# Two-layer encoder with pooling, memory attention, gated attention and gated feed-forward

A Trainium2 kernel in raw Bass, and a series of changes to it. Each change is traced through the code, then its result is given.

The host code first builds one list, `steps`, and hands out panel, job, accumulator and store numbers through `take`; each engine then walks that list and emits its own part of every step. Weight panels are loaded into four RAW slots, split into a high half in WH and a low half in WL (two slots each), and multiplied on the tensor engine into ACCP, from which the vector engine evacuates them. Most transposes (those of probabilities apart), sums of squares and other small products are numbered jobs that alternate between two halves of MISC. Many buffers share bytes at fixed offsets, such as VT and MKTOK at `o_vt` or L3 and WP at `o_l3`. Only counting semaphores order the engines: raw_loaded, hi_ready, lo_ready and panel_used for panels, misc_done and misc_free for jobs, and others for squares, stores and splits.

## The inputs

The reference program's inputs, by name, type and shape:

~~~text
x_prompt: float32 [1, 512, 1024]
x_sample: float32 [1, 64, 1024]
state_pool: float32 [1, 1, 15, 512]
cache_fox_k: float32 [1, 256, 8, 64]
cache_fox_v: float32 [1, 256, 8, 64]
cache_fox_logf: float32 [1, 256, 8]
cache_mem_k: float32 [2, 1, 256, 4, 128]
cache_mem_v: float32 [2, 1, 256, 4, 128]
mem_prompt: float32 [1, 256, 1024]
g_mix: float32 [2, 1024]
w_in: float32 [2, 1024, 1024]
w_out: float32 [2, 1024, 1024]
q_norm_mem: float32 [2, 128]
g_mem: float32 [2, 1024]
w_mem_kv: float32 [2, 1024, 1024]
k_norm_mem: float32 [2, 128]
w_pool: float32 [1, 4, 128, 128]
pool_scale: float32 [1, 512]
q_norm_fox: float32 [1, 64]
g_kv: float32 [1024]
w_kv: float32 [1024, 1032]
k_norm_fox: float32 [64]
b_f: float32 [8]
g_ffn: float32 [2, 1024]
w_gu: float32 [2, 1024, 5632]
w_down: float32 [2, 2816, 1024]
~~~

## The kernel

This version passes the check below. Parts that the changes do not touch are left out, as marked.

~~~python
from contextlib import ExitStack
import numpy as np
import concourse.bass as bass
from concourse import mybir
F32 = mybir.dt.float32
F32R = mybir.dt.float32r
BF16 = mybir.dt.bfloat16
ACT = mybir.ActivationFunctionType
ALU = mybir.AluOpType
AX = mybir.AxisListType
P = 128
EPS = 1e-6
WINDOWS = (2, 4, 8, 16)
NEG = -1.0e38
RAW_SLOTS = 4
SPLIT_SLOTS = 2
def at(base, per=0, i=0):
    if isinstance(i, int) or per == 0:
        return base + (per * i if per else 0)
    return i * per + base
class Step:
    def __init__(self, kind=None, p=None, g=None, view=None, ncol=None, moving=None, evac=None, c=None,
# ... lines 23 to 70 left out
def encoder_kernel(nc, ins, outs):
    x_prompt, x_sample = ins["x_prompt"], ins["x_sample"]
    D = x_prompt.shape[2]
    L = x_prompt.shape[1]
    LS = x_sample.shape[1]
    T = L + LS
    KC = D // P
    DEPTH = ins["w_in"].shape[0]
    FF = ins["w_down"].shape[1]
    FC = FF // P
    MT_TOK = ins["mem_prompt"].shape[1]
    MK = MT_TOK // P
    HIST = ins["state_pool"].shape[2]
    PAST = ins["cache_fox_k"].shape[1]
    PK = PAST // P
    FH = ins["cache_fox_k"].shape[2]
    FD = ins["cache_fox_k"].shape[3]
    W2 = D // 2
    HC = W2 // P
    HALF = T // 2
    TT = L // P
    NT = TT + 1
    assert L % P == 0 and LS == 64 and DEPTH == 2 and HC == 4 and FD == 64 and FC % 2 == 0
    assert TT == 4 and MK == 2 and PK == 2 and HALF <= 512
    SUB = [(FC + 3 - s) // 4 for s in range(4)]
    SUB0 = [sum(SUB[:s]) for s in range(4)]
    assert sum(SUB) == FC and max(SUB) <= KC
    steps = []
    count = {"panel": 0, "acc": 0, "job": 0, "sq": 0, "xs": 0, "ys": 0, "unit": 0, "normed": 0, "store": 0,
             "zero": 0, "win": 0, "r": 0, "h": 0, "rm": 0, "msq": 0, "pool": 0, "bank": 0}
    panel_shape = []
    units_before, sq_of_norm, branch_bank = {}, {}, {}
    def take(what, n=1):
        count[what] += n
        if what == "job":
            for m in range(count["job"] - n, count["job"]):
                units_before[m] = count["unit"]
        return count[what] - n
    def add(kind, **f):
        s = Step(kind=kind, **f)
        steps.append(s)
        return s
    def panel(view, nk, ncol=P):
        p = take("panel")
        panel_shape.append((nk, ncol))
        return p
    def group(view, ncol, moving, evac, **f):
        p = panel(view, KC, ncol)
        g = take("acc")
        add("group", p=p, g=g, view=view, ncol=ncol, moving=moving, **f)
        add("evac", p=p, g=g, evac=evac, **f)
        return g
    def square(buf, c, g, width):
        return add("square", s=take("sq"), buf=buf, c=c, g=g, width=width).s
    def norm(s, buf, c, gain, width, block):
        n = add("norm", s=s, m=take("job"), n=take("normed"), buf=buf, c=c, gain=gain,
                width=width, block=block, layer=layer).n
        sq_of_norm[n] = s
        return n
    def turn(name, **f):
        return add("turn", name=name, m=take("job"), **f).m
    def store(name, **f):
        return add("store", name=name, o=take("store"), **f).o
    def resid(layer, which, nsub, pbase):
        f = dict(units=count["unit"], layer=layer, which=which, nsub=nsub, p=pbase, g=take("acc", KC), o=count["store"],
# ... lines 136 to 143 left out
    def colsof(w, n0, n1):
        return lambda: w[:, :, n0:n1]
# ... lines 146 to 151 left out
    def attend(layer, branches):
# ... lines 153 to 175 left out
        before = dict(jobs=count["job"], s=count["sq"], g=count["acc"])
        lag = lambda n, by: twos[n - by] if 0 <= n - by < len(twos) else None
        for n in range(len(twos) + 4):
            new, scaled, turned, valued, closed = (lag(n, by) for by in range(5))
            if closed and closed.last:
                add("branch_hi", two=closed)
            if new:
                add("scores", two=new, m=before["jobs"], s=before["s"], g=before["g"])
            if closed and closed.last:
                add("branch_lo", two=closed)
            if scaled:
                add("scale_probs", two=scaled)
            for e in range(2):
                if new:
                    add("exp", r=new.rows[e])
                if turned:
                    add("turn_probs", r=turned.rows[e], first=turned.first and e == 0, g=before["g"])
            if valued:
                add("values", two=valued, g=before["g"])
    xsq_of = {}
    for layer in range(DEPTH):
        fill, pend = [], []
        def spread(n):
            for _ in range(min(n, len(fill))):
                fill.pop(0)()
        def normed_head(kind, c, g, width, then=None):
            def squares(turn_):
                s = square(kind, c, g, width)
# ... lines 204 to 207 left out
        def step_group(n, make):
            make()
            for z in [z for z in pend if z[0] <= n and z[2] != "sq"]:
                pend.remove(z)
                z[1](n)
            while norms:
                done = norms.pop(0)()
                if thens:
                    f = thens.pop(0)
                    if f is not None:
                        pend.append((n + 1, f(done), "turn"))
            for z in [z for z in pend if z[0] <= n + 1 and z[2] == "sq"][:1]:
                pend.remove(z)
                z[1](n + 1)
# ... lines 222 to 234 left out
        def mem_split(c):
            return lambda: add("mem_split", layer=layer, c=c, s=take("msq"), jobs=marks["memt", layer])
# ... lines 237 to 240 left out
            def make(n=n, c=c, kind=kind):
                g = group(colsof(w_in[layer], c * P, (c + 1) * P), P, "x", kind, c=c % HC,
                          first=n == 0, xs=layer * 2 * KC, layer=layer)
                if n == 0:
                    rjob[0] = take("job")
                    steps.insert(len(steps) - 1, Step(kind="r", m=rjob[0], r=take("r"), s=xsq_of[layer], layer=layer))
                    marks["r"] = steps[-2] if layer == 0 else None
                if n == 1:
                    steps[-2].r = marks["r"]
                if kind == "u":
                    def windows(turn_):
                        pn = take("pool")
                        add("windows", c=c, n=pn, g=count["acc"], o=take("win", c + 4))
                        def product_(turn_):
                            add("pool", c=c, m=take("job"), y=take("ys"), n=pn)
                        pend.append((turn_ + 1, product_, "pool"))
                    pend.append((n + 1, windows, "win"))
                else:
                    pend.append((n + 2, normed_head(kind, c % HC, g, T, None), "sq"))
# ... lines 260 to 268 left out
                fill.append(lambda: add("load_caches", layer=layer, m=marks["memt", layer], mh=(layer + 1) * KC))
                fill.append(lambda: add("rm", m=take("job"), r=take("rm")))
                if layer == 1:
                    fill += [lambda c_=c_: add("split_kv", c=c_, ys=take("ys")) for c_ in range(KC)]
            if n >= 1:
                spread(2 if layer == 0 else 3)
        for c in [c_ for k in range(HC) for c_ in (k, HC + k)]:
            kind = "mk" if c < HC else "mv"
            def make(c=c, kind=kind):
                g = group(colsof(w_mem[layer], c * P, (c + 1) * P), P, "m", kind, c=c % HC,
                          first=c == 0, xs=layer * KC, layer=layer)
                if kind == "mk":
                    pend.append((now + 1, normed_head("mk", c, g, MT_TOK,
                                                      lambda n_: lambda turn_: turn("mk", c=c, n=n_, layer=layer)), "sq"))
                else:
                    pend.append((now + 1, lambda turn_: turn("mv", c=c % HC, g=g, layer=layer), "turn"))
# ... lines 285 to 291 left out
            turn("cmk", layer=layer)
            while pend:
                step_group(now, lambda: None)
                now += 1
            store("mem", layer=layer, m=count["job"])
        else:
            for c in [2 * HC] + [c_ for k in range(HC) for c_ in (k, HC + k)]:
                kind = "fk" if c < HC else ("fv" if c < 2 * HC else "gate")
                ncol = P if c < 2 * HC else FH
                def make(c=c, kind=kind, ncol=ncol):
                    spread(len(fill))
                    g = group(colsof(w_kv, c * P, c * P + ncol), ncol, "y", kind, c=c % HC,
                              first=kind == "gate", xs=0, layer=layer)
                    def stored(n_):
                        def turned(turn_):
                            m = turn("fk", c=c, n=n_)
                            store("fk", c=c, m=m)
                        return turned
                    if kind == "fk":
                        pend.append((now + 1, normed_head("fk", c, g, T, stored), "sq"))
                    elif kind == "fv":
                        pend.append((now + 1, lambda turn_: turn("fv", c=c % HC, g=g), "turn"))
                    else:
                        def gates(turn_):
                            turn("gate", g=g)
                            add("log_sigmoid", m=count["job"])
                            store("logf")
                            turn("cfk")
                            turn("cmk", layer=layer)
                            pend.append((turn_ + 2, lambda t_: add("cumsum", m=take("job")), "cumsum"))
                        pend.append((now + 1, gates, "turn"))
                step_group(now, make)
                now += 1
                if c == HC:
                    store("mem", layer=layer, m=count["job"])
            while pend:
                step_group(now, lambda: None)
                now += 1
            store("fv", m=count["job"])
        attend(layer, [("mem", range(HC))] if layer == 0 else [("mem", range(HC)), ("fox", range(FH))])
# ... lines 332 to 347 left out
    NPANEL = count["panel"]
    GATE_STEPS = 8
    F_STEPS = 7
    DVE_CONSTS = 6 + sum(w - 1 for w in WINDOWS)
    base = 16640
    ctx = ExitStack()
    with ctx:
        def place(name, shape, dt, offset):
            return nc.alloc_sbuf_tensor_at(name, shape, dt, offset=offset)
        XB = KC * T * 4
# ... lines 358 to 365 left out
        X = place("X", [P, KC, T], F32, o_x)
        XH = place("XH", [P, KC, T], F32R, o_xh)
        XL = place("XL", [P, KC, T], F32R, o_xh + XB)
        HH = place("HH", [P, FC, T], F32R, o_hh)
        HL = place("HL", [P, FC, T], F32R, o_hl)
        RAW = place("RAW", [P, RAW_SLOTS, KC, P], F32, o_raw)
        WH = place("WH", [P, SPLIT_SLOTS, KC, P], F32R, o_wh)
        WL = place("WL", [P, SPLIT_SLOTS, KC, P], F32R, o_wl)
        top = [o_e]
        def small(name, shape, dt):
            size = 2 if dt == BF16 else 4
            for n in shape[1:]:
                size *= n
            size = (size + 31) // 32 * 32
            t = place(name, shape, dt, top[0])
            top[0] += size
            assert top[0] <= 229344, name
            return t
        R = small("R", [P, T], F32)
        RM = small("RM", [P, MT_TOK], F32)
        SQ = small("SQ", [P, 2, T], F32)
        ACC = small("ACC", [P, T], F32)
        TG = small("TG", [P, T], F32)
        TU = small("TU", [P, T], F32)
        TGU = [TG, TU]
        MSQ = [slice(0, MT_TOK), slice(MT_TOK, 2 * MT_TOK)]
        IDENT = small("IDENT", [P, P], F32)
        ONES = small("ONES", [P, P], F32)
        BLK = small("BLK", [P, P], F32)
        IDB = small("IDB", [P, P], BF16)
        MASK = small("MASK", [P, P], BF16)
        NVEC = 8 * 7 + 4 + HC + 2
        VROW = small("VROW", [NVEC, P], F32)
        VEC = small("VEC", [P, NVEC], F32)
        GQ = small("GQ", [P, 4], F32)
        BF = small("BF", [FH, 1], F32)
        EPSC = small("EPSC", [P, 2], F32)
        INVC = small("INVC", [P, HC, 16], F32)
        STAT = small("STAT", [P, 3, 4], F32)
        FP = small("FP", [96, L + PAST + LS], BF16)
        NFP = small("NFP", [96, L + PAST + LS], BF16)
        CL = small("CL", [P, PK, FH], F32)
        G_MIX, G_FFN, G_KV, G_MEM = 0, 16, 32, 40
        QN_M, KN_M, PSC, QN_F, KN_F = 56, 58, 60, 64, 65
        a0 = o_hh + XB
        b0 = o_hl + XB
        c0 = o_xh
        MB = KC * MT_TOK * 4
        MH = place("MH", [P, KC, MT_TOK], F32R, a0)
        ML = place("ML", [P, KC, MT_TOK], F32R, b0)
        MTR = place("MTR", [P, KC, MT_TOK], F32, a0 + MB)
        MRAW = place("MRAW", [P, MK, D], F32, b0 + MB)
        UW = HIST + L + HIST + LS
        U = place("U", [P, HC, UW], F32, a0 + 2 * MB)
        FQ = place("FQ", [P, HC, T], F32, a0 + 2 * MB)
        o_l3 = a0 + 2 * MB + HC * UW * 4
        L3 = place("L3", [P, NT + PK, 96], F32, o_l3)
        WP = place("WP", [P, HC, P], F32, o_l3)
        TRI = place("TRI", [P, L], F32, o_l3 + (NT + PK) * 96 * 4)
        assert o_l3 + (NT + PK) * 96 * 4 + L * 4 <= o_hl
        ZQ = place("ZQ", [P, HC, T], F32, b0 + 2 * MB)
        o_cfv = b0 + 2 * MB + HC * T * 4
        CFV = place("CFV", [P, PK, W2], F32, o_cfv)
        HRAW = place("HRAW", [HIST, W2], F32, o_cfv)
        SEL = place("SEL", [96, FH, P], BF16, o_cfv + PK * W2 * 4)
        assert o_cfv + PK * W2 * 4 + FH * P * 2 <= o_raw
        PR = place("PR", [P, 6, 512], F32, a0)
        FT = place("FT", [96, L + PAST + LS], F32, a0)
        PT = place("PT", [P, 4, 512], F32, b0)
        STG = [place("STG0", [P, NT, P], F32, b0 + MB + 4096), place("STG1", [P, NT, P], F32, a0 + MB + 4096)]
        CMK = place("CMK", [P, MK, W2], F32, a0 + MB)
        CFK = place("CFK", [P, PK, W2], F32, a0 + MB + 4096)
        PST = place("PST", [HIST, 2, W2], F32, a0 + MB + 4096)
        CMV = place("CMV", [P, MK, W2], F32, b0 + MB)
        XR = place("XR", [P, TT, D], F32, o_hh)
        XRS = place("XRS", [LS, D], F32, o_hl)
        FK = place("FK", [P, HC, T], F32, c0)
        PW = place("PW", [P, 2, UW], F32, o_hl + XB // 2)
        o_vt = c0 + HC * T * 4
        VT = place("VT", [P, NT, W2], F32, o_vt)
        MKTOK = place("MKTOK", [P, MK, W2], F32, o_vt)
        PD = place("PD", [P, 2, T], F32, o_hh + XB // 2)
        o_c1 = o_vt + NT * W2 * 4
        CFKT = place("CFKT", [P, HC, PAST], F32, o_c1)
        MKT = place("MKT", [P, HC, MT_TOK], F32, o_c1 + 4096)
        MV = place("MV", [P, MK, W2], F32, o_c1 + 8192)
        CMKT = place("CMKT", [P, HC, MT_TOK], F32, o_c1 + 12288)
        YST = [place(f"YST{k}", [P, NT, P], F32, c0 + k * NT * P * 4) for k in range(2)]
        assert o_c1 + 16384 <= o_hh
        LG = small("LG", [P, 6, NT, FH], F32)
        ACCP = ctx.enter_context(nc.psum_tensor("ACCP", [P, 2, 2, 512], F32))
        MISC = ctx.enter_context(nc.psum_tensor("MISC", [P, 2, 2, 512], F32))
        def sem(name):
            return ctx.enter_context(nc.semaphore(name))
        raw_loaded = [sem(f"raw_loaded{i}") for i in range(RAW_SLOTS)]
        hi_ready, lo_ready = sem("hi_ready"), sem("lo_ready")
        panel_used, acc_free = sem("panel_used"), sem("acc_free")
        misc_done, misc_free = sem("misc_done"), sem("misc_free")
        sq_ready, sq_free = sem("sq_ready"), sem("sq_free")
        msq_ready, msq_free = sem("msq_ready"), sem("msq_free")
        half_taken = sem("half_taken")
        xh_ready, xl_ready = sem("xh_ready"), sem("xl_ready")
        yh_ready, yl_ready = sem("yh_ready"), sem("yl_ready")
        mh_ready, ml_ready = sem("mh_ready"), sem("ml_ready")
        r_ready, rm_ready = sem("r_ready"), sem("rm_ready")
        ln_done = sem("ln_done")
# ... lines 472 to 493 left out
        block = ctx.enter_context(nc.Block())
        def halves(w):
            return [(0, w)] if w <= 512 and w != T else [(0, HALF), (HALF, T)]
        def moving_of(kind):
# ... lines 498 to 506 left out
        BUF = {"q": ZQ, "fq": FQ, "mk": MKT, "fk": FK}
# ... lines 508 to 513 left out
        def evac(s, dve, v):
            dve.wait_ge(panel_used, s.p + 1)
            ps = ACCP[:, s.g % 2]
            if s.evac in ("mk", "mv"):
                dve.wait_ge(rm_ready, s.layer + 1)
                dst = MKT[:, s.c] if s.evac == "mk" else TGU[s.c % 2][:, 0:MT_TOK]
                v.tensor_tensor(dst, ps[:, 0, 0:MT_TOK], RM[:], ALU.mult).then_inc(acc_free, 1)
                return
            dve.wait_ge(r_ready, 2 * s.layer + 1)
            if s.evac == "u":
                for dst, b, lo, hi, r0 in ((HIST, 0, 0, HALF, 0), (HIST + HALF, 1, 0, L - HALF, HALF),
                                           (2 * HIST + L, 1, L - HALF, HALF, L)):
                    v.tensor_tensor(U[:, s.c, dst:dst + hi - lo], ps[:, b, lo:hi], R[:, r0:r0 + hi - lo], ALU.mult)\
                        .then_inc(acc_free if r0 == L else half_taken, 1)
                return
            if s.evac == "gate":
                for b, (lo, hi) in enumerate(halves(T)):
                    v.tensor_tensor(TG[0:FH, lo:hi], ps[0:FH, b, 0:hi - lo], R[0:FH, lo:hi], ALU.mult).then_inc(f_evac, 1)
                dve.wait_ge(f_evac, 2)
                dve.wait_ge(clf_loaded, 32)
                v.tensor_scalar(TG[0:FH], TG[0:FH], BF[:, 0:1], None, ALU.add).then_inc(acc_free, 1)
                return
            dst = {"q": ZQ[:, s.c], "fq": FQ[:, s.c], "fk": FK[:, s.c], "fv": TGU[s.c % 2][:]}[s.evac]
            for b, (lo, hi) in enumerate(halves(T)):
                v.tensor_tensor(dst[:, lo:hi], ps[:, b, 0:hi - lo], R[:, lo:hi], ALU.mult)\
                    .then_inc(acc_free if b else half_taken, 1)
        def windows(s, dve, v):
            w = WINDOWS[s.c]
            done = s.o
            dve.wait_ge(acc_free, s.g)
            dve.wait_ge(misc_free, marks["hist"] + 1)
            dve.wait_ge(pads_ready, 1)
            dve.wait_ge(consts_dve, DVE_CONSTS)
            sums = U[:, s.c]
            for n in range(s.c + 1):
                lo = 2 ** (n + 1) - 1
                if done:
                    dve.wait_ge(window_done, done)
                v.tensor_tensor(PW[:, n % 2, lo:UW], sums[:, lo:UW], sums[:, lo - 2 ** n:UW - 2 ** n], ALU.add).then_inc(window_done, 1)
                done += 1
                sums = PW[:, n % 2]
            if s.n >= 2:
                dve.wait_ge(yl_pooled, s.n - 1)
            dve.wait_ge(window_done, done)
            d, u = PD[:, s.n % 2], U[:, s.c]
            q0, s0 = HIST, 2 * HIST + L
            v.scalar_tensor_tensor(d[:, w - 1:L], sums[:, q0 + w - 1:q0 + L], 1.0 / w, u[:, q0 + w - 1:q0 + L], ALU.mult, ALU.subtract).then_inc(window_done, 1)
            v.scalar_tensor_tensor(d[:, L:T], sums[:, s0:s0 + LS], 1.0 / w, u[:, s0:s0 + LS], ALU.mult, ALU.subtract).then_inc(window_done, 1)
            v.tensor_tensor(d[:, 0:w - 1], sums[:, q0:q0 + w - 1], INVC[:, s.c, 0:w - 1], ALU.mult).then_inc(window_done, 1)
            dve.wait_ge(window_done, done + 3)
            v.tensor_tensor(d[:, 0:w - 1], d[:, 0:w - 1], u[:, q0:q0 + w - 1], ALU.subtract).then_inc(pooled_in, 1)
# ... lines 565 to 576 left out
        VECTORS = [(G_MIX, G_MIX + 16, ins["g_mix"].rearrange("l (k p) -> (l k) p", p=P)),
# ... lines 578 to 583 left out
        def _(sp):
            def load(p, src, per=0, i=0):
                nk, ncol = panel_shape[p]
                src = src if not callable(src) else src()
                if p >= RAW_SLOTS:
                    sp.wait_ge(lo_ready, at(p - RAW_SLOTS + 1, per, i))
                sp.dma_start(RAW[:, p % RAW_SLOTS, 0:nk, 0:ncol], src).then_inc(raw_loaded[p % RAW_SLOTS], 16)
            for tt in range(TT):
                sp.dma_start(XR[:, tt], x_prompt[0, tt * P:(tt + 1) * P]).then_inc(xin_loaded[tt], 16)
                if tt == 0:
                    sp.dma_start(XRS[:], x_sample[0]).then_inc(xin_loaded[TT], 16)
            for n0, n1, src in VECTORS[4:]:
                sp.dma_start(VROW[n0:n1], src).then_inc(vec_loaded, 16)
            for e in range(2):
                sp.dma_start(VROW[QN_F:QN_F + 1, e * FD:(e + 1) * FD], ins["q_norm_fox"]).then_inc(vec_loaded, 16)
                sp.dma_start(VROW[KN_F:KN_F + 1, e * FD:(e + 1) * FD], ins["k_norm_fox"].rearrange("(a d) -> a d", a=1)).then_inc(vec_loaded, 16)
            load(0, next(s for s in steps if s.p == 0 and s.kind == "group").view)
            sp.wait_ge(xin_loaded[TT - 1], 16)
            for s in steps:
                if s.kind == "group":
                    if s.p:
                        load(s.p, s.view)
                elif s.kind == "resid" and s.which == "out":
                    with sp.Fori(0, KC // 4) as i:
                        cols = [sp.snap(i * (4 * P) + k * P) for k in range(4)]
                        for k in range(4):
                            load(s.p + k, w_out[s.layer][:, :, bass.ds(cols[k], P)], 4, i)
                elif s.kind == "resid":
                    with sp.Fori(0, KC) as i:
                        col = sp.snap(i * P)
                        for k in range(4):
                            load(s.p + k, w_down[s.layer][:, SUB0[k]:SUB0[k] + SUB[k], bass.ds(col, P)], 4, i)
                    if s.final:
                        sp.wait_ge(misc_free, s.m + KC)
                        sp.dma_start(outs["y_prompt"][0].rearrange("(t p) d -> p t d", p=P)[:, :, D - P:D],
                                     YST[1][:, 0:TT]).then_inc(y_last_stored, 16)
                elif s.kind == "up":
                    with sp.Fori(0, FC // 2) as i:
                        cols = [sp.snap(i * (2 * P) + (k // 2) * P + (k % 2) * FF) for k in range(4)]
                        for k in range(4):
                            load(s.p + k, w_gu[s.layer][:, :, bass.ds(cols[k], P)], 4, i)
# ... lines 625 to 708 left out
        def _(act):
# ... lines 710 to 722 left out
            for s in steps:
# ... lines 724 to 727 left out
                elif s.kind == "turn":
# ... lines 729 to 739 left out
                    elif s.name == "mem":
                        src = ps[:, :, :].rearrange("p b (k t) -> p (b k) t", t=P)
                        a.activation(MTR[:, :, s.t * P:(s.t + 1) * P], src, ACT.Copy).then_inc(misc_free, 1)
                    elif s.name == "hist":
                        src = ps[:, 0, 0:HC * 16].rearrange("p (k t) -> p k t", t=16)[:, :, 0:HIST]
                        a.activation(U[:, :, HIST + L:2 * HIST + L], src, ACT.Copy).then_inc(misc_free, 1)
                    elif s.name == "mk":
                        a.activation(MKTOK[:, :, s.c * P:(s.c + 1) * P],
                                     ps[:, 0, 0:MT_TOK].rearrange("p (t c) -> p t c", c=P), ACT.Copy).then_inc(misc_free, 1)
                    elif s.name == "mv":
                        a.activation(MV[:, :, s.c * P:(s.c + 1) * P],
                                     ps[:, 0, 0:MT_TOK].rearrange("p (t c) -> p t c", c=P), ACT.Copy).then_inc(misc_free, 1)
                    elif s.name in ("cmk", "cfk"):
                        dst = CMKT if s.name == "cmk" else CFKT
# ... lines 754 to 767 left out
                    elif s.name == "gate":
                        act.wait_ge(consts_dve, DVE_CONSTS)
                        a.activation(LG[:, 1, 0:TT], ps[:, 0, 0:TT * FH].rearrange("p (t h) -> p t h", h=FH), ACT.Copy).then_inc(ln_done, 1)
                        a.activation(LG[0:LS, 1, TT], ps[0:LS, 0, TT * FH:NT * FH], ACT.Copy).then_inc(misc_free, 1)
                elif s.kind == "square":
# ... lines 773 to 775 left out
                    else:
                        act.wait_ge(misc_free, NT + 1)
                        src = X[:, s.c]
                    if s.s >= 2:
                        act.wait_ge(sq_free, s.s - 1)
                    a.activation(SQ[:, s.s % 2, 0:s.width], src, ACT.Square).then_inc(sq_ready, 1)
                elif s.kind == "split_x0":
                    act.wait_ge(misc_free, NT + 1)
                    a.activation(XH[:, s.c], X[:, s.c], ACT.Copy, scale=VEC[:, G_MIX + s.c:G_MIX + s.c + 1]).then_inc(xh_ready, 1)
                elif s.kind == "split_kv":
                    a.activation(HH[:, s.c], X[:, s.c], ACT.Copy, scale=VEC[:, G_KV + s.c:G_KV + s.c + 1]).then_inc(yh_ready, 1)
                elif s.kind == "mem_split":
                    act.wait_ge(misc_free, s.jobs)
                    if s.s >= 2:
                        act.wait_ge(msq_free, s.s - 1)
                    a.activation(TU[:, MSQ[s.s % 2]], MTR[:, s.c], ACT.Square).then_inc(msq_ready, 1)
                    v = G_MEM + KC * s.layer + s.c
                    a.activation(MH[:, s.c], MTR[:, s.c], ACT.Copy, scale=VEC[:, v:v + 1]).then_inc(mh_ready, 1)
                elif s.kind in ("r", "rm"):
                    act.wait_ge(misc_done, s.m + 1)
                    if s.kind == "r":
                        r_scale(act, a, s.m, s.r)
                    else:
                        a.activation(RM[:], MISC[:, s.m % 2, 0, 0:MT_TOK], ACT.Ln, bias=EPSC[:, 0:1], scale=1.0 / D).then_inc(misc_free, 1)
                        act.wait_ge(misc_free, s.m + 1)
                        a.activation(RM[:], RM[:], ACT.Exp, scale=-0.5).then_inc(rm_ready, 1)
                elif s.kind == "norm":
                    act.wait_ge(misc_done, s.m + 1)
                    n = FD if s.block else P
                    hv = halves(s.width)
# ... lines 806 to 808 left out
                    act.wait_ge(misc_free, s.m + 1)
                    a.activation(SQ[:, s.s % 2, 0:s.width], SQ[:, s.s % 2, 0:s.width], ACT.Exp, scale=-0.5).then_inc(inv_ready, 1)
                elif s.kind == "pool":
                    act.wait_ge(misc_done, s.m + 1)
                    scale = VEC[:, PSC + s.c:PSC + s.c + 1]
                    for k, (lo, hi) in enumerate(halves(T)):
                        a.activation(HH[:, s.c, lo:hi], MISC[:, s.m % 2, k, 0:hi - lo], ACT.Copy, scale=scale).then_inc(yh_ready if k else ln_done, 1)
                    for k, (lo, hi) in enumerate(halves(T)):
                        a.activation(PD[:, s.n % 2, lo:hi], MISC[:, s.m % 2, k, 0:hi - lo], ACT.Copy, scale=scale).then_inc(misc_free if k else ln_done, 1)
                elif s.kind == "log_sigmoid":
                    act.wait_ge(gate_steps, 1)
# ... lines 820 to 857 left out
                elif s.kind == "resid":
# ... lines 859 to 875 left out
                    def body(i, last, s=s, gain=gain):
                        nb, ns = s.body, s.nsub
                        for k in range(nb):
# ... lines 879 to 889 left out
                            act.wait_ge(sq_free, at(s.s + k - 1, nb, i))
                            a.activation(SQ[:, (s.s + k) % 2], X[:, n], ACT.Square).then_inc(sq_ready, 1)
                            a.activation(XH[:, n], X[:, n], ACT.Copy, scale=VEC[:, bass.ds(n + gain, 1)]).then_inc(xh_ready, 1)
                    turns = KC // s.body
# ... lines 894 to 904 left out
                elif s.kind == "up":
                    def up_body(i, first, last, s=s):
                        for k in range(4):
                            if last:
# ... lines 909 to 911 left out
                            if first and k == 0:
                                act.wait_ge(misc_done, s.m + 1)
                                r_scale(act, a, s.m, s.r)
                                a.preload_act_table_set("silu_and_others")
                            j = i * 2 + k // 2
                            if k % 2 == 0:
                                act.wait_ge(acc_free, at(s.g + k + 1, 4, i))
                                a.activation(TG[:], TG[:], ACT.Silu).then_inc(silu_done, 1)
                            else:
                                act.wait_ge(h_ready, at(s.j + k // 2 + 1, 2, i))
# ... lines 922 to 924 left out
                        up_body(i, False, False)
                    up_body(FC // 2 - 1, False, True)
                    a.preload_act_table_set("natural_log_exp_and_others")
        @block.vector
        def _(dve):
            v = nc.vector
            v.memset(ONES[:], 1.0).then_inc(consts_dve, 1)
            v.memset(BLK[:], 0.0).then_inc(consts_dve, 1)
            v.memset(EPSC[:], EPS).then_inc(consts_dve, 1)
            v.memset(LG[:], 0.0).then_inc(consts_dve, 1)
            dve.wait_ge(consts_dve, 2)
            v.memset(BLK[0:FD, 0:FD], 1.0).then_inc(consts_dve, 1)
            v.memset(BLK[FD:P, FD:P], 1.0).then_inc(consts_dve, 1)
            for gi, w in enumerate(WINDOWS):
                for t in range(w - 1):
                    v.memset(INVC[:, gi, t:t + 1], 1.0 / (t + 1)).then_inc(consts_dve, 1)
            v.memset(U[:, :, 0:HIST], 0.0).then_inc(pads_ready, 1)
            def split_lo(q, per=0, i=0):
                if q >= NPANEL:
                    return
                nk, ncol = panel_shape[q]
                dve.wait_ge(hi_ready, at(q + 1, per, i))
                v.tensor_tensor(WL[:, q % SPLIT_SLOTS, 0:nk, 0:ncol], RAW[:, q % RAW_SLOTS, 0:nk, 0:ncol],
                                WH[:, q % SPLIT_SLOTS, 0:nk, 0:ncol], ALU.subtract).then_inc(lo_ready, 1)
            def split_lo_x(dst, x, gain, hi):
                return v.scalar_tensor_tensor(dst, x, gain, hi, ALU.mult, ALU.subtract)
            def sum_squares(q, width, first, acc, per=0, i=0):
                dve.wait_ge(sq_ready, at(q + 1, per, i))
                if first:
                    return v.tensor_copy(acc, SQ[:, q % 2, 0:width]).then_inc(sq_free, 1)
                dve.wait_ge(sq_free, at(q, per, i))
                return v.tensor_tensor(acc, acc, SQ[:, q % 2, 0:width], ALU.add).then_inc(sq_free, 1)
            for s in steps:
                if s.kind == "first_panel":
                    split_lo(s.p)
                elif s.kind == "group":
                    split_lo(s.p + 2)
                elif s.kind == "square" and s.g is None:
                    sum_squares(s.s, T, s.c == 0, ACC[:])
                elif s.kind == "split_x0":
                    dve.wait_ge(xh_ready, s.xs + 1)
                    split_lo_x(XL[:, s.c], X[:, s.c], VEC[:, G_MIX + s.c:G_MIX + s.c + 1], XH[:, s.c]).then_inc(xl_ready, 1)
                elif s.kind == "split_kv":
                    dve.wait_ge(yh_ready, s.ys + 1)
                    split_lo_x(HL[:, s.c], X[:, s.c], VEC[:, G_KV + s.c:G_KV + s.c + 1], HH[:, s.c]).then_inc(yl_ready, 1)
                elif s.kind == "mem_split":
                    dve.wait_ge(msq_ready, s.s + 1)
                    if s.c == 0:
                        v.tensor_copy(TG[:, 0:MT_TOK], TU[:, MSQ[s.s % 2]]).then_inc(msq_free, 1)
                    else:
                        dve.wait_ge(msq_free, s.s)
                        v.tensor_tensor(TG[:, 0:MT_TOK], TG[:, 0:MT_TOK], TU[:, MSQ[s.s % 2]], ALU.add).then_inc(msq_free, 1)
                    dve.wait_ge(mh_ready, KC * s.layer + s.c + 1)
                    vv = G_MEM + KC * s.layer + s.c
                    split_lo_x(ML[:, s.c], MTR[:, s.c], VEC[:, vv:vv + 1], MH[:, s.c]).then_inc(ml_ready, 1)
                elif s.kind == "norm":
# ... lines 981 to 983 left out
                    b = BUF[s.buf][:, s.c]
                    if s.n == 0:
                        dve.wait_ge(gate_act, 2)
                    v.scalar_tensor_tensor(b, b, gain, SQ[:, s.s % 2, 0:s.width], ALU.mult, ALU.mult).then_inc(sq_free, 1)
                elif s.kind == "evac":
                    evac(s, dve, v)
                elif s.kind == "windows":
                    windows(s, dve, v)
                elif s.kind == "pool":
                    pool(s, dve, v)
                elif s.kind == "log_sigmoid":
                    dve.wait_ge(misc_free, s.m)
                    y = LG[:, 1]
                    v.scalar_tensor_tensor(LG[:, 2], y, -1.0, y, ALU.mult, ALU.max).then_inc(gate_steps, 1)
                    dve.wait_ge(gate_act, 3)
                    v.tensor_scalar(LG[:, 4], LG[:, 3], 1.0, None, ALU.add).then_inc(gate_steps, 1)
                    dve.wait_ge(gate_steps, 2)
                    v.scalar_tensor_tensor(LG[:, 3], LG[:, 4], -1.0, LG[:, 3], ALU.add, ALU.subtract).then_inc(gate_steps, 1)
                    v.reciprocal(LG[:, 2], LG[:, 4]).then_inc(gate_steps, 1)
                    dve.wait_ge(gate_steps, 4)
                    v.tensor_tensor(LG[:, 2], LG[:, 2], LG[:, 3], ALU.mult).then_inc(gate_steps, 1)
                    dve.wait_ge(gate_act, 4)
                    dve.wait_ge(gate_steps, 5)
                    v.tensor_tensor(LG[:, 5], LG[:, 5], LG[:, 2], ALU.subtract).then_inc(gate_steps, 1)
                    dve.wait_ge(gate_steps, 6)
                    v.scalar_tensor_tensor(LG[:, 0], y, 0.0, LG[:, 5], ALU.min, ALU.subtract).then_inc(gate_steps, 1)
                    v.memset(L3[:], 0.0).then_inc(gate_steps, 1)
                    dve.wait_ge(gate_steps, GATE_STEPS)
# ... lines 1012 to 1107 left out
        def _(pe):
            t = nc.tensor
            def product(p, g, nk, ncol, hi, lo, width, k0, first, last, per=0, i=0, ready=None, r=None, order=None):
                pe.wait_ge(lo_ready, at(p + 1, per, i))
                q = p % SPLIT_SLOTS
# ... lines 1113 to 1125 left out
            def misc_ready(m, per=0, i=0):
                if m >= 2 or per:
                    pe.wait_ge(misc_free, at(m - 1, per, i))
                if units_before.get(m, 0):
                    pe.wait_ge(probs_ready, units_before[m])
                    pe.wait_ge(pt_ready, units_before[m])
            def turn_blocks(m, blocks):
                for k, (dst, src, n) in enumerate(blocks):
                    last = t.transpose(dst, src, IDENT[0:n, 0:n])
                last.then_inc(misc_done, 1)
            def sums(m, mat, src, width):
                hv = halves(width)
                for k, (lo, hi) in enumerate(hv):
                    last = t.matmul(MISC[:, m % 2, k, 0:hi - lo], mat[:], src[:, lo:hi], start=True, stop=True)
                last.then_inc(misc_done, 1)
            def sum_of_squares(s):
                misc_ready(s.m)
                pe.wait_ge(sq_free, s.s)
                sums(s.m, ONES, ACC, T)
            pe.wait_ge(consts, 6)
            pe.wait_ge(consts_dve, DVE_CONSTS)
            for s in steps:
                if s.kind == "group":
                    hi, lo, sem_, width = moving_of(s.moving)
                    if s.g >= 2:
# ... lines 1151 to 1153 left out
                elif s.kind == "turn":
# ... lines 1155 to 1170 left out
                    elif s.name == "mk":
                        pe.wait_ge(sq_free, sq_of_norm[s.n] + 1)
                        turn_blocks(s.m, [(ps[:, 0, k * P:(k + 1) * P], MKT[:, s.c, k * P:(k + 1) * P], P) for k in range(MK)])
                    elif s.name == "mv":
# ... lines 1175 to 1190 left out
                    elif s.name in ("fk", "fv"):
                        if s.name == "fk":
                            pe.wait_ge(sq_free, sq_of_norm[s.n] + 1)
                            src = FK[:, s.c]
                        else:
# ... lines 1196 to 1202 left out
                                    + [(ps[0:LS, 0, TT * FH:NT * FH], TG[0:FH, L:T], FH)])
                elif s.kind == "r" and s.layer:
                    sum_of_squares(s)
                elif s.kind == "rm":
                    misc_ready(s.m)
                    pe.wait_ge(ml_ready, KC * (s.r + 1))
                    sums(s.m, ONES, TG, MT_TOK)
                elif s.kind == "norm":
                    misc_ready(s.m)
                    pe.wait_ge(sq_ready, s.s + 1)
                    sums(s.m, BLK if s.block else ONES, SQ[:, s.s % 2], s.width)
                elif s.kind == "pool":
                    pe.wait_ge(pooled_in, s.n + 1)
                    pe.wait_ge(wp_loaded, 16)
                    misc_ready(s.m)
                    sums(s.m, WP[:, s.c], PD[:, s.n % 2], T)
                elif s.kind == "cumsum":
# ... lines 1220 to 1225 left out
                    for k in range(PK):
                        t.matmul(MISC[0:96, s.m % 2, 1, k * P:n], L3[:, NT + k], TRI[:, 0:n - k * P], start=k == 0, stop=False)
                    t.matmul(MISC[0:96, s.m % 2, 1, PAST:n], L3[0:LS, TT], TRI[0:LS, 0:LS], start=False, stop=True).then_inc(misc_done, 1)
                elif s.kind == "scores":
                    two = s.two
# ... lines 1231 to 1237 left out
                    if two.att == "mem":
                        for r in two.rows:
                            kt = MKT if r.t < TT else CMKT
                            t.matmul(scores_bank(r)[:, 0:r.nk], ZQ[:, r.h, r.t * P:r.t * P + r.nq], kt[:, r.h],
                                     start=True, stop=True).then_inc(scores_ready, 1)
                    else:
                        for part in range(2 if two.t == TT else 1):
# ... lines 1245 to 1254 left out
                        for r in two.rows:
                            S = scores_bank(r)
# ... lines 1257 to 1335 left out
                elif s.kind == "up":
                    def up_body(i, first, s=s):
                        for k in range(4):
                            pe.wait_ge(acc_free, at(s.g + k - 1, 4, i))
                            product(s.p + k, s.g + k, KC, P, XH, XL, T, 0, True, True, 4, i,
                                    [(xl_ready, s.xs + c + 1) for c in range(KC)] if first and k == 0 else None)
                            if first and k == 0:
                                misc_ready(s.m)
                                pe.wait_ge(sq_free, s.s)
                                sums(s.m, ONES, ACC, T)
                    up_body(0, True)
                    with pe.Fori(1, FC // 2) as i:
                        up_body(i, False)
_INS = ["x_prompt", "x_sample", "state_pool", "cache_fox_k", "cache_fox_v", "cache_fox_logf", "cache_mem_k",
        "cache_mem_v", "mem_prompt", "g_mix", "w_in", "w_out", "q_norm_mem", "g_mem", "w_mem_kv", "k_norm_mem",
        "w_pool", "pool_scale", "q_norm_fox", "g_kv", "w_kv", "k_norm_fox", "b_f", "g_ffn", "w_gu", "w_down"]
def kernel(**inputs):
    import concourse.bacc as bacc
    from concourse.bass_utils import run_bass_kernel_spmd
    B, L, D = inputs["x_prompt"].shape
    DB, LS, _ = inputs["x_sample"].shape
    NA, _, HIST, PW = inputs["state_pool"].shape
    _, _, FH, FD = inputs["cache_fox_k"].shape
    DEPTH, _, M, MHEADS, MD = inputs["cache_mem_k"].shape
# ... lines 1360 to 1368 left out
    for name in _INS:
        a = np.ascontiguousarray(inputs[name])
        arrays[f"in_{name}"] = a
        ins[name] = nc.dram_tensor(f"in_{name}", a.shape, mybir.dt.from_np(a.dtype), kind="ExternalInput").ap()
    outs = {name: nc.dram_tensor(f"out_{name}", shape, F32, kind="ExternalOutput").ap() for name, shape in shapes.items()}
# ... lines 1374 to 1377 left out
~~~

## The check

Each version is built for the chip and then run in the instruction-level simulator with its race detector on. The run must end, and the outputs must be finite and agree with the reference within bounds. A version can fail by a data race (a PSUM bank conflict among them), a semaphore race, a deadlock, NaN or inf, wrong values, a read of memory that it has not written, or a refusal by the build. The simulator fills memory that was never written with NaN and refuses most reads of bytes that still belong to an earlier tile.

## Change 1, to the kernel above

~~~diff
--- before.py
+++ after.py
@@ -295,7 +295,7 @@
                 now += 1
             store("mem", layer=layer, m=count["job"])
         else:
-            for c in [2 * HC] + [c_ for k in range(HC) for c_ in (k, HC + k)]:
+            for c in [2 * HC] + list(range(2 * HC)):
                 kind = "fk" if c < HC else ("fv" if c < 2 * HC else "gate")
                 ncol = P if c < 2 * HC else FH
                 def make(c=c, kind=kind, ncol=ncol):
@@ -957,8 +957,6 @@
             for s in steps:
                 if s.kind == "first_panel":
                     split_lo(s.p)
-                elif s.kind == "group":
-                    split_lo(s.p + 2)
                 elif s.kind == "square" and s.g is None:
                     sum_squares(s.s, T, s.c == 0, ACC[:])
                 elif s.kind == "split_x0":
@@ -987,6 +985,7 @@
                     v.scalar_tensor_tensor(b, b, gain, SQ[:, s.s % 2, 0:s.width], ALU.mult, ALU.mult).then_inc(sq_free, 1)
                 elif s.kind == "evac":
                     evac(s, dve, v)
+                    split_lo(s.p + 2)
                 elif s.kind == "windows":
                     windows(s, dve, v)
                 elif s.kind == "pool":
~~~

The layer 1 key/value loop takes all "fk" groups before the "fv" groups, and the vector engine calls split_lo(s.p + 2) after evac instead of at the group step. Two things are to be checked: whether the "mem" store, now behind some "fk" stores, reads MKTOK before VT covers it, and whether waits on panel_used, hi_ready and lo_ready form no cycle.

The order becomes 8, 0, 1, 2, 3, 4, 5, 6, 7, and the store still follows c == HC, now the sixth group. An "fk" turn falls two steps behind its group, so chunks 0, 1 and 2 are turned and stored ahead of "mem". Group c == HC is also the first "fv" group, and its turn is queued for `now + 1`, the seventh step. `m=count["job"]` is read before that job is taken, and the "mk" turns that fill MKTOK are over by the gate's step. The store therefore waits only for jobs in front of it, and VT is filled behind it. The "fv" groups, now neighbours, take TG and TU in turn; the evac of chunk c + 2 waits for panel_used from its own product, which the tensor engine runs behind the turn of chunk c.

`group` adds "group" and "evac" together, so each panel still gets one `split_lo(s.p + 2)`. `product` p waits for lo_ready p + 1, supplied after evac p - 2. Evac p waits for panel_used p + 1, given by product p, and for r_ready (rm_ready for "mk" and "mv"), whose "r" or "rm" step stands before it. The call that follows needs hi_ready p + 3: its slot p % 2 was freed by product p, and its load waits only for lo_ready p - 1. In layer 0 evac 0's r_ready rests on product 1, within which the tensor engine sums the squares, but product 1 has its lo_ready 2 from the "first_panel" steps; no other wait points to a later panel, so there is no cycle.

Verdict: it passes the check.

Result: the version passed the check.

## Change 2, to the kernel above

~~~diff
--- before.py
+++ after.py
@@ -97,9 +97,9 @@
     assert sum(SUB) == FC and max(SUB) <= KC
     steps = []
     count = {"panel": 0, "acc": 0, "job": 0, "sq": 0, "xs": 0, "ys": 0, "unit": 0, "normed": 0, "store": 0,
-             "zero": 0, "win": 0, "r": 0, "h": 0, "rm": 0, "msq": 0, "pool": 0, "bank": 0}
+             "zero": 0, "win": 0, "r": 0, "h": 0, "rm": 0, "msq": 0, "pool": 0, "bank": 0, "split_sq": 0}
     panel_shape = []
-    units_before, sq_of_norm, branch_bank = {}, {}, {}
+    units_before, sq_of_norm, job_of_norm, branch_bank = {}, {}, {}, {}
     def take(what, n=1):
         count[what] += n
         if what == "job":
@@ -121,11 +121,12 @@
         add("evac", p=p, g=g, evac=evac, **f)
         return g
     def square(buf, c, g, width):
-        return add("square", s=take("sq"), buf=buf, c=c, g=g, width=width).s
+        return add("square", s=take("sq"), n=None if g is None else take("split_sq"), buf=buf, c=c, g=g, width=width).s
     def norm(s, buf, c, gain, width, block):
         n = add("norm", s=s, m=take("job"), n=take("normed"), buf=buf, c=c, gain=gain,
                 width=width, block=block, layer=layer).n
         sq_of_norm[n] = s
+        job_of_norm[n] = count["job"] - 1
         return n
     def turn(name, **f):
         return add("turn", name=name, m=take("job"), **f).m
@@ -383,15 +384,18 @@
             return t
         R = small("R", [P, T], F32)
         RM = small("RM", [P, MT_TOK], F32)
+        SQL = place("SQL", [P, 2, T], F32R, top[0])
         SQ = small("SQ", [P, 2, T], F32)
+        SQH = small("SQH", [P, T], F32R)
         ACC = small("ACC", [P, T], F32)
         TG = small("TG", [P, T], F32)
         TU = small("TU", [P, T], F32)
         TGU = [TG, TU]
         MSQ = [slice(0, MT_TOK), slice(MT_TOK, 2 * MT_TOK)]
         IDENT = small("IDENT", [P, P], F32)
+        ONESR = place("ONESR", [P, P], F32R, top[0])
         ONES = small("ONES", [P, P], F32)
-        BLK = small("BLK", [P, P], F32)
+        BLK = small("BLK", [P, P], F32R)
         IDB = small("IDB", [P, P], BF16)
         MASK = small("MASK", [P, P], BF16)
         NVEC = 8 * 7 + 4 + HC + 2
@@ -402,7 +406,6 @@
         EPSC = small("EPSC", [P, 2], F32)
         INVC = small("INVC", [P, HC, 16], F32)
         STAT = small("STAT", [P, 3, 4], F32)
-        FP = small("FP", [96, L + PAST + LS], BF16)
         NFP = small("NFP", [96, L + PAST + LS], BF16)
         CL = small("CL", [P, PK, FH], F32)
         G_MIX, G_FFN, G_KV, G_MEM = 0, 16, 32, 40
@@ -421,6 +424,7 @@
         o_l3 = a0 + 2 * MB + HC * UW * 4
         L3 = place("L3", [P, NT + PK, 96], F32, o_l3)
         WP = place("WP", [P, HC, P], F32, o_l3)
+        FP = place("FP", [96, L + PAST + LS], BF16, o_l3)
         TRI = place("TRI", [P, L], F32, o_l3 + (NT + PK) * 96 * 4)
         assert o_l3 + (NT + PK) * 96 * 4 + L * 4 <= o_hl
         ZQ = place("ZQ", [P, HC, T], F32, b0 + 2 * MB)
@@ -462,6 +466,7 @@
         panel_used, acc_free = sem("panel_used"), sem("acc_free")
         misc_done, misc_free = sem("misc_done"), sem("misc_free")
         sq_ready, sq_free = sem("sq_ready"), sem("sq_free")
+        sqh_ready, sql_ready = sem("sqh_ready"), sem("sql_ready")
         msq_ready, msq_free = sem("msq_ready"), sem("msq_free")
         half_taken = sem("half_taken")
         xh_ready, xl_ready = sem("xh_ready"), sem("xl_ready")
@@ -779,6 +784,10 @@
                     if s.s >= 2:
                         act.wait_ge(sq_free, s.s - 1)
                     a.activation(SQ[:, s.s % 2, 0:s.width], src, ACT.Square).then_inc(sq_ready, 1)
+                    if s.g is not None:
+                        if s.n:
+                            act.wait_ge(misc_done, job_of_norm[s.n - 1] + 1)
+                        a.activation(SQH[:, 0:s.width], src, ACT.Square).then_inc(sqh_ready, 1)
                 elif s.kind == "split_x0":
                     act.wait_ge(misc_free, NT + 1)
                     a.activation(XH[:, s.c], X[:, s.c], ACT.Copy, scale=VEC[:, G_MIX + s.c:G_MIX + s.c + 1]).then_inc(xh_ready, 1)
@@ -929,12 +938,12 @@
         def _(dve):
             v = nc.vector
             v.memset(ONES[:], 1.0).then_inc(consts_dve, 1)
-            v.memset(BLK[:], 0.0).then_inc(consts_dve, 1)
+            v.memset(BLK[:].bitcast(F32), 0.0).then_inc(consts_dve, 1)
             v.memset(EPSC[:], EPS).then_inc(consts_dve, 1)
             v.memset(LG[:], 0.0).then_inc(consts_dve, 1)
             dve.wait_ge(consts_dve, 2)
-            v.memset(BLK[0:FD, 0:FD], 1.0).then_inc(consts_dve, 1)
-            v.memset(BLK[FD:P, FD:P], 1.0).then_inc(consts_dve, 1)
+            v.memset(BLK[0:FD, 0:FD].bitcast(F32), 1.0).then_inc(consts_dve, 1)
+            v.memset(BLK[FD:P, FD:P].bitcast(F32), 1.0).then_inc(consts_dve, 1)
             for gi, w in enumerate(WINDOWS):
                 for t in range(w - 1):
                     v.memset(INVC[:, gi, t:t + 1], 1.0 / (t + 1)).then_inc(consts_dve, 1)
@@ -961,6 +970,11 @@
                     split_lo(s.p + 2)
                 elif s.kind == "square" and s.g is None:
                     sum_squares(s.s, T, s.c == 0, ACC[:])
+                elif s.kind == "square":
+                    dve.wait_ge(sq_ready, s.s + 1)
+                    dve.wait_ge(sqh_ready, s.n + 1)
+                    v.tensor_tensor(SQL[:, s.s % 2, 0:s.width], SQ[:, s.s % 2, 0:s.width], SQH[:, 0:s.width],
+                                    ALU.subtract).then_inc(sql_ready, 1)
                 elif s.kind == "split_x0":
                     dve.wait_ge(xh_ready, s.xs + 1)
                     split_lo_x(XL[:, s.c], X[:, s.c], VEC[:, G_MIX + s.c:G_MIX + s.c + 1], XH[:, s.c]).then_inc(xl_ready, 1)
@@ -1209,8 +1223,12 @@
                     sums(s.m, ONES, TG, MT_TOK)
                 elif s.kind == "norm":
                     misc_ready(s.m)
-                    pe.wait_ge(sq_ready, s.s + 1)
-                    sums(s.m, BLK if s.block else ONES, SQ[:, s.s % 2], s.width)
+                    pe.wait_ge(sql_ready, s.n + 1)
+                    mat = BLK if s.block else ONESR
+                    for k, (lo, hi) in enumerate(halves(s.width)):
+                        t.matmul(MISC[:, s.m % 2, k, 0:hi - lo], mat[:], SQH[:, lo:hi], start=True, stop=False)
+                        last = t.matmul(MISC[:, s.m % 2, k, 0:hi - lo], mat[:], SQL[:, s.s % 2, lo:hi], start=False, stop=True)
+                    last.then_inc(misc_done, 1)
                 elif s.kind == "pool":
                     pe.wait_ge(pooled_in, s.n + 1)
                     pe.wait_ge(wp_loaded, 16)
~~~

Norm sums of squares now multiply F32R halves, SQH and SQL (over SQ), by BLK or ONESR (over ONES), and FP moves to o_l3. Two things are to be checked: whether sqh_ready, sql_ready and misc_done order every write and read of the single SQH and of SQL over SQ, and whether FP is written only after the last reads of L3 and WP.

The scalar engine rewrites SQH only after `act.wait_ge(misc_done, job_of_norm[s.n - 1] + 1)`, behind the matmuls of the previous norm, whose step precedes this square. The vector engine waits for sq_ready and sqh_ready, writes SQL over the SQ slot and raises sql_ready, for which the tensor engine waits. The norm writes SQ again only after misc_done `s.m + 1`. That place holds.

FP's 1664 bytes fit inside L3's 2688. FP holds the "cumsum" product, whose last matmul raises misc_done behind L3's reads, and L3 already lay over WP. That place holds.

`ONESR = place("ONESR", [P, P], F32R, top[0])` is followed by `ONES = small(...)` at the same offset. Only `v.memset(ONES[:], 1.0)` fills those bytes; no instruction writes ONESR. The "mem" scores contract all 128 partitions of `ZQ[:, r.h, r.t * P:r.t * P + r.nq]`, so their norms have no block and pick ONESR in `mat = BLK if s.block else ONESR`. The first such matmul reads a never-written tensor over bytes belonging to ONES, and the simulator refuses it. The bytes do hold 1.0; what is refused is reading them as ONESR.

Verdict: it reads memory that it has not written, or goes out of bounds.

Result: the version read memory that it had not written, or went out of bounds.

~~~text
RuntimeError: Attempt to read data for sbuf tensor ONESR_66 (id: 23) accessed memory that's potentially conflicting with
  - ONES_67 (line 357, 
~~~

## Change 3, to the kernel above

~~~diff
--- before.py
+++ after.py
@@ -179,12 +179,12 @@
             new, scaled, turned, valued, closed = (lag(n, by) for by in range(5))
             if closed and closed.last:
                 add("branch_hi", two=closed)
+            if scaled:
+                add("scale_probs", two=scaled)
             if new:
                 add("scores", two=new, m=before["jobs"], s=before["s"], g=before["g"])
             if closed and closed.last:
                 add("branch_lo", two=closed)
-            if scaled:
-                add("scale_probs", two=scaled)
             for e in range(2):
                 if new:
                     add("exp", r=new.rows[e])
@@ -987,6 +987,7 @@
                     v.scalar_tensor_tensor(b, b, gain, SQ[:, s.s % 2, 0:s.width], ALU.mult, ALU.mult).then_inc(sq_free, 1)
                 elif s.kind == "evac":
                     evac(s, dve, v)
+                    split_lo(s.p + 2)
                 elif s.kind == "windows":
                     windows(s, dve, v)
                 elif s.kind == "pool":
~~~

In attend, "scale_probs" is added before "scores" and "branch_lo", and the vector engine gains a split_lo(s.p + 2) call after evac beside the one at the group step. Two things are to be checked: whether each panel is written to WL and counted in lo_ready exactly once, and whether "scale_probs" waits only on work that no engine has queued behind it.

`group` adds a "group" step and an "evac" step with the same p. The vector engine now calls `split_lo(s.p + 2)` at both, and each call ends in `.then_inc(lo_ready, 1)`. The "first_panel" steps supply panels 0 and 1, so lo_ready stands at 2. The call at group 0 reads RAW slot 2 for panel 2 and brings lo_ready to 3.

The load of panel 6 goes to slot 6 % 4 = 2 and waits for lo_ready at 6 - 4 + 1 = 3, so it may now overwrite that slot. After evac 0 the second `split_lo(2)` waits only for hi_ready 3, which is already met, and reads RAW slot 2 again. Nothing orders this read against the load: a data race. The surplus increment also brings lo_ready to 4 before panel 3 is split; the RAW race comes first, opened at lo_ready 3.

"scale_probs" takes `twos[n - 1]`, whose "scores" and "exp" steps were added in the previous iteration. Placed earlier, it still stands behind them, so that place holds.

Verdict: it fails with a data race.

Result: the version failed with a data race.

~~~text
RaceCondition: Single-core race (core 0)
READ(RAW_54) without proper synchronization with prior op WRITE(RAW_54) that updates raw_loaded2 to 32, but this READ only waited on raw_loaded2 >= 16. The prior op is SDMA packets on HWDGE queue of SP (qSPDynamicHW) engines 0,1,2,3,4,5,6,7,8,9,10,11,12,13,14,15 (#18 on engine 0).
Prior Instruction I-139 :  SP DMACopy wait:S[lo_ready]>=3 out=[dt.float32@RAW_54_set+2048:[[4096, 128], [128, 8], [1, 128]]] in=[dt.float32@in_w_in_set:[[1024, 128], [131072, 8], [1, 128]]] queue=qSPDynamicHW mode=Copy oob_is_err=True cce_op=AluOpType.bypass single_packet=False ant_dge_precooked=True  update:S[raw_loaded2]+=16
[cut]
~~~

## Change 4, to the kernel above

~~~diff
--- before.py
+++ after.py
@@ -179,12 +179,12 @@
             new, scaled, turned, valued, closed = (lag(n, by) for by in range(5))
             if closed and closed.last:
                 add("branch_hi", two=closed)
+            if scaled:
+                add("scale_probs", two=scaled)
             if new:
                 add("scores", two=new, m=before["jobs"], s=before["s"], g=before["g"])
             if closed and closed.last:
                 add("branch_lo", two=closed)
-            if scaled:
-                add("scale_probs", two=scaled)
             for e in range(2):
                 if new:
                     add("exp", r=new.rows[e])
@@ -957,8 +957,6 @@
             for s in steps:
                 if s.kind == "first_panel":
                     split_lo(s.p)
-                elif s.kind == "group":
-                    split_lo(s.p + 2)
                 elif s.kind == "square" and s.g is None:
                     sum_squares(s.s, T, s.c == 0, ACC[:])
                 elif s.kind == "split_x0":
~~~

In attend, "scale_probs" is added before "scores" and "branch_lo", and the vector engine's split_lo(s.p + 2) call at the group step is removed. Two things are to be checked: whether "scale_probs" depends only on steps queued ahead of it on each engine, and whether every panel that product awaits through lo_ready has a split_lo call that fills its WL slot.

`lag(n, 1)` gives "scale_probs" the entry `twos[n - 1]`. Its "scores" step and both "exp" steps were added in iteration n - 1, when it was `new`, so they stand ahead of "scale_probs" in every engine's walk of `steps`. Moving it before the "scores" and "branch_lo" of iteration n leaves that place sound.

The call at the "group" step served panel p + 2, and "first_panel" serves panels 0 and 1. With the "group" branch gone, lo_ready stops at 2. Products 0 and 1 need 1 and 2 and go through, bringing panel_used to 2. `product` 2 then waits in `pe.wait_ge(lo_ready, at(p + 1, per, i))` for 3.

The vector engine meanwhile reaches evac 2 and waits in `dve.wait_ge(panel_used, s.p + 1)` for 3, which only product 2 can give. Its split calls for the later "resid" and "up" loops stand behind this wait. The loads stop too: panel 6 needs lo_ready 6 - 4 + 1 = 3. The tensor engine waits for the vector engine, the vector engine for the tensor engine, and the kernel deadlocks.

Verdict: it deadlocks.

Result: the version deadlocked.

~~~text
DeadlockException: Deadlock detected!
simulate(): machine quiescent with 45 timeline(s) still parked — deadlock:
  core 0 I-139: parked on SemWait { wait: SyncWait { sync_type: semaphore, id: 105, ant_name: Some("lo_ready"), wait_mode: sem_ge_imm, wait_value: Some(3), wait_reg: None }, receive_overhead_ns: 0 }
  core 0 I-2558: parked on SemWait { wait: SyncWait { sync_type: semaphore, id: 106, ant_name: Some("panel_used"), wait_mode: sem_ge_imm, wait_value: Some(3), wait_reg: None }, receive_overhead_ns: 11 }
  core 0 I-4521: parked on DeviceAcquire { device: Engine { engine: PE, component: WAIT_STAGE }, role: OTHER, parts: DeviceParts { mask: 65535, mode: 0 } }
[cut]
~~~
